# A change to a kernel

A Trainium2 kernel in raw Bass. Each change is traced through the code before it is run; then its result is given, and at the end why.

## The inputs

From the reference program:

~~~python
D_MODEL = 1024
BATCH = 1
SEQ = 1024
DEPTH = 1
POOL_WINDOWS = (2, 4, 8, 16)
N_POOL_GROUPS = len(POOL_WINDOWS)
POOL_GROUP = D_MODEL // 8
POOL_WIDTH = POOL_GROUP * N_POOL_GROUPS
HEAD_DIM = 64
N_HEADS = D_MODEL // HEAD_DIM
N_KV_GROUPS = 2
HEADS_PER_GROUP = N_HEADS // N_KV_GROUPS
ATTN_WIDTH = N_HEADS * HEAD_DIM
N_NSA_BRANCHES = 3
KV_WIDTH = N_NSA_BRANCHES * 2 * N_KV_GROUPS * HEAD_DIM
CMP_BLOCK = 32
CMP_STRIDE = 16
CMP_HIDDEN = 128
SLC_BLOCK = 64
SLC_TOP_N = 8
WINDOW = 512
Q_BLOCK = 32
ROPE_THETA = 10000.0
SCALE = HEAD_DIM ** -0.5
FORCE_BONUS = 1000.0
NEG_INF = -1e30
N_MERGE = 2
OFF_Q = POOL_WIDTH
OFF_KV = OFF_Q + ATTN_WIDTH
OFF_NSA_G = OFF_KV + KV_WIDTH
OFF_MERGE_G = OFF_NSA_G + N_NSA_BRANCHES * N_HEADS
IN_WIDTH = OFF_MERGE_G + N_MERGE * D_MODEL
D_FF = 2752
CONV_WIDTH = 3
EPS = 1e-6
GRID_W = 64
NA_HEAD_DIM = 64
NA_WIDTH = D_MODEL // 2
NA_HEADS = NA_WIDTH // NA_HEAD_DIM
NA_KH = 8
NA_KW = 16
GLA_HEADS = 4
GLA_DK = GLA_DV // 2
def setup_inputs(seed=0):
    out = dict(first_inputs(seed))
    for name, value in second_inputs(seed + 1).items():
        if name != "x":
            out[name + "_2"] = value
    return out
def setup_inputs(seed=0):
    import zlib
    import numpy as np
    out = dict(_drawn_inputs(seed))
    spreads = {}
    factors = {'q_norm_w': 8.0,
     'k_norm_w': 8.0,
     'cmp_b1': 8.0,
     'conv_b': 3.439,
     'ln_mix_g_2': 3.94,
     'na_rpb_2': 193.86,
     'gla_gate_bias_fwd_2': 5.443,
     'gla_gate_bias_bwd_2': 5.61,
     'gla_norm_g_2': 22.239,
     'ln_ff_g_2': 12.552,
     'ln_final_g_2': 21.677}
    for name, (base, spread) in spreads.items():
        noise = np.random.default_rng([zlib.crc32(name.encode()), seed]).standard_normal(out[name].shape)
        drawn = base * np.exp(spread * noise) if base else spread * noise
        out[name] = __import__('jax').numpy.asarray(drawn.astype(out[name].dtype))
    for name, factor in factors.items():
        out[name] = (out[name] * factor).astype(out[name].dtype)
    return out
~~~

## The kernel

This version passes the check below. Parts that the changes do not touch are left out, as marked.

~~~python
import numpy as np
import concourse.bass as bass
from concourse import mybir
from concourse.alu_op_type import AluOpType as ALU
F32 = mybir.dt.float32
F32R = mybir.dt.float32r
ACT = mybir.ActivationFunctionType
AX = mybir.AxisListType
P = 128
T = 1024
D = 1024
KC = D // P
EPS = 1e-6
BIG = 1e30
N_GROUPS, HEAD = 2, 64
N_HEADS = D // HEAD
HPG = N_HEADS // N_GROUPS
N_POOL = 4
CMP_STRIDE, CMP_BLOCK = 16, 32
# ... lines 20 to 24 left out
QT = T // P
N_GATE = 3 * N_HEADS
D_FF1 = 2752
FF1_TILES = -(-D_FF1 // P)
GRID_W, GRID_H = 64, T // 64
NA_HEADS, NA_KH, NA_KW = 8, 8, 16
NA_PAIRS = NA_HEADS // 2
N_DR = 2 * NA_KH - 1
GLA_HEADS, GLA_DK, GLA_DV, GLA_CHUNK = 4, 64, 128, 64
D_FF2 = 4 * D
FF2_TILES = D_FF2 // P
GROUP = 8
# ... lines 37 to 42 left out
U_BR = U_G1 + KC
# ... lines 44 to 60 left out
def build(nc, a, out):
    at = -(-nc.sbuf_base // 32) * 32
    KB = 1024
    def sb(name, shape, offset, dt=F32):
        return nc.alloc_sbuf_tensor_at(name, [P] + list(shape), dt, offset=offset)
    def fix(name, shape, dt=F32):
        nonlocal at
        t = sb(name, shape, at, dt)
        at += -(-int(np.prod(shape)) * 4 // 32) * 32
        return t
    def sem(name):
        return nc.alloc_semaphore(name)
    IDENT = fix("IDENT", [P])
# ... lines 74 to 77 left out
    X_AT = at
    X = fix("X", [KC, T])
    H_AT = at
    HHI = fix("HHI", [KC, T], F32R)
    HLO = fix("HLO", [KC, T], F32R)
    RAW = fix("RAW", [2, KC * P])
    WHI = fix("WHI", [2, KC * P], F32R)
    WLO = fix("WLO", [2, KC * P], F32R)
    R = at
    W_AT = R + 64 * KB
    W = [sb(f"W{i}", [T], W_AT + 4 * KB * i) for i in range(5)]
# ... lines 89 to 97 stand in the diff
    SIN = sb("SIN", [T], R + 60 * KB)
    at = R + 84 * KB
    HEADS_MEAN = fix("HEADS_MEAN", [P])
    ROTATE = fix("ROTATE", [P])
    QK_W = fix("QK_W", [4])
    QS_W = fix("QS_W", [1])
    GATE = fix("GATE", [QT, N_GATE])
# ... lines 105 to 114 left out
    MASK_W = fix("MASK_W", [5 * P])
    ROW_OK = fix("ROW_OK", [1])
    PS = nc.alloc_psum_tensor("PS", [P, 8 * 512], F32)
    PAIR = [PS[:, 0:T], PS[:, T:2 * T]]
    SIDE = [PS[:, 2 * T:3 * T], PS[:, 3 * T:4 * T]]
    assert TOP_N == 8 and WIN == 4 * P
    w_loaded = [sem("w_loaded0"), sem("w_loaded1")]
    w_hi = sem("w_hi")
    w_lo = sem("w_lo")
    job_done = sem("job_done")
# ... lines 125 to 131 left out
        sem(n) for n in ("pool_sum", "pooled_done", "pool_mm", "pool_y", "pool_hi", "pool_lo"))
    sq2_done, ms_done, ln2_done, rst2_done = (
        sem(n) for n in ("sq2_done", "ms_done", "ln2_done", "rst2_done"))
    qn_done, rot_done, rope_done, vt_done, v_done = (
        sem(n) for n in ("qn_done", "rot_done", "rope_done", "vt_done", "v_done"))
# ... lines 137 to 164 left out
    def product(pe, slot, job_slot, hi, lo, kcs=KC, block=0, ready=None):
# ... lines 166 to 193 left out
    def pe_unit(pe, u, hi, lo, ready=None, outs=1):
        pe.wait_ge(w_lo, u + 1)
        for o in range(outs):
            j = jobs_before(u) + o
            if j >= 2:
                pe.wait_ge(evacuated, j - 1)
            product(pe, u % 2, j % 2, hi, lo, KC // outs, o * (KC // outs), ready)
    h_hi = lambda k: HHI[:, k, :]
    h_lo = lambda k: HLO[:, k, :]
# ... lines 203 to 224 left out
        for first, src in ((True, ACC), (False, SQ[1])):
# ... lines 226 to 230 left out
    def act_rstd(act, n):
        act.wait_ge(mean_done, n + 1)
        nc.scalar.activation(LN_B[:, :], SIDE[0], ACT.Ln, bias=EPS_T[:, 0:1]).then_inc(ln_done, 1)
        act.wait_ge(ln_done, n + 1)
        nc.scalar.activation(RSTD[:, :], LN_B[:, :], ACT.Exp, scale=-0.5).then_inc(rstd_done, 1)
    def dve_hf(dve, n, x, k):
# ... lines 237 to 239 left out
        nc.vector.scalar_tensor_tensor(HF[k % 2][:, :], x[:, k, :], NORM_W[:, n, k:k + 1], RSTD[:, :],
                                       ALU.mult, ALU.mult).then_inc(hf_done, 1)
    def dve_norm(dve, n, x):
        dve.wait_ge(rstd_done, n + 1)
        dve_hf(dve, n, x, 0)
        for k in range(KC):
            if k + 1 < KC:
                dve_hf(dve, n, x, k + 1)
            dve.wait_ge(hhi_done, 8 * n + k + 1)
            nc.vector.tensor_tensor(HLO[:, k, :], HF[k % 2][:, :], HHI[:, k, :].bitcast(F32),
                                    ALU.subtract).then_inc(h_ready, 1)
    def act_norm_hi(act, n):
        for k in range(KC):
# ... lines 253 to 259 stand in the diff
        return N_GATE if i == 2 else P
    def act_z1_step(act, u):
        if u < U_MIX:
            act_split(act, u + 2)
        v = u - 1
        if v in ROPE:
            r = ROPE.index(v)
            act.wait_ge(ms_done, r + 1)
            nc.scalar.activation(W[2][:, :], SIDE[0], ACT.Ln, bias=EPS_T[:, 0:1]).then_inc(ln2_done, 1)
# ... lines 269 to 271 left out
            nc.scalar.activation(W[3][:, :], W[2][:, :], ACT.Exp, scale=-0.5).then_inc(rst2_done, 1)
        if v in TURNED:
# ... lines 274 to 276 left out
            src = SIDE[0][:, 0:QT * n].rearrange("p (t c) -> p t c", c=n)
            if i == 2:
                nc.scalar.activation(GATE[:, :, :], src, ACT.Sigmoid).then_inc(v_done, 1)
            else:
                nc.scalar.copy((VS, VW)[i][:, :, :], src).then_inc(v_done, 1)
        if U_POOL <= v < U_Q:
# ... lines 283 to 285 left out
            nc.scalar.activation(W[4][:, :], SIDE[0], ACT.Copy, scale=POOL_SC[:, v:v + 1]).then_inc(pool_y, 1)
# ... lines 287 to 308 left out
    def dve_window_sums(dve, g):
        dve.wait_ge(evacuated, g + 1)
        src, n = W[0], 0
        base = g * (g + 1)
        for s in range(g + 1):
# ... lines 314 to 319 left out
            src, n = dst, n + 2
# ... lines 321 to 330 left out
    def seq(dve, ins):
        counts["dve"] += 1
        ins.then_inc(dve_seq, 1)
        dve.wait_ge(dve_seq, counts["dve"])
# ... lines 335 to 422 left out
    def dve_mix(dve):
        for i in range(4):
# ... lines 425 to 427 left out
            for b in range(2):
# ... lines 429 to 435 left out
                nc.vector.tensor_tensor(MP[b][:, :], SG[b][:, :], PAIR[j % 2], ALU.mult).then_inc(evacuated, 1)
    def pool_mix(pool):
# ... lines 438 to 441 left out
        pool.dma_start(CW1[:, :, :, :], a["cw1"].rearrange("v p c h -> p v c h")).then_inc(cw1_in, 16)
# ... lines 443 to 445 left out
    CW1 = sb("CW1", [2, 16, P], X_AT)
    BLK = sb("BLK", [2, 16, N_GROUPS, HEAD], X_AT + 16 * KB)
    HID = sb("HID", [2, P], W_AT + 16 * KB)
    HG = sb("HG", [2, P], W_AT + 17 * KB)
    HT = sb("HT", [P], W_AT + 18 * KB)
# ... lines 451 to 459 stand in the diff
            dve.wait_ge(job_done, jobs_before(U_G1))
            seq(dve, nc.vector.memset(BLK[:, :, :, :, N_CMP:HEAD], 0.0))
        if t < 2:
            kv, src = t, (KCR, VCR)[t]
            for g in range(N_GROUPS):
                rows = slice(HEAD * g, HEAD * g + HEAD)
                tok = src[rows, :].rearrange("p (n c e) -> p n c e", c=8, e=2)
                pos = POS[rows, kv, :].rearrange("p (c e) -> p c e", e=2)
                for e in range(2):
                    for hh in range(2):
                        last = nc.vector.tensor_tensor(
                            BLK[HEAD * e:HEAD * e + HEAD, kv, 8 * hh:8 * hh + 8, g, 0:N_CMP],
# ... lines 472 to 484 stand in the diff
                nc.vector.memset(z[:, :], 0.0)
# ... lines 486 to 491 stand in the diff
            for e in range(2):
                last = nc.vector.tensor_copy(HTV[:, :, e, :], SIDE[1][:, 0:P].rearrange("p (g n) -> p g n", g=2))
            last.then_inc(ht_done, 1)
        if t == 5:
            dve.wait_ge(cmp_mm, 1)
            for g in range(2):
                rows = slice(HEAD * g, HEAD * g + HEAD)
                nc.vector.tensor_copy(KCZ[g][rows, :], SIDE[0][rows, 0:HEAD])
# ... lines 500 to 512 stand in the diff
        if t == 6:
            act_cmp_exp(act, 0)
    def pe_compress(pe, t):
        if t == 2:
            pe.wait_ge(cw1_in, 16)
            for kv in range(2):
                pe.wait_ge(blk_done, kv + 1)
# ... lines 520 to 522 left out
                last.then_inc(hid_mm, 1)
        if t == 4:
            pe.wait_ge(gelu_done, 1)
            for kv in range(2):
                nc.tensor.transpose(SIDE[kv][:, 0:P], HG[:, kv, :], IDENT[:, :]).then_inc(ht_mm, 1)
        if t == 5:
            pe.wait_ge(ht_done, 1)
# ... lines 530 to 534 left out
                                        start=True, stop=True)
            last.then_inc(cmp_mm, 1)
        if t == 6:
            pe.wait_ge(cmp_done, 1)
# ... lines 539 to 548 stand in the diff
    at = W_AT + 10 * KB
# ... lines 550 to 659 stand in the diff
        if c >= 2:
            pe.wait_ge(pt_copied, c - 1)
        for x in range(4):
# ... lines 663 to 702 stand in the diff
        nc.scalar.copy(PCT[s % 2][:, :, :], T_PS[c % 2].rearrange("p (x q) -> p x q", q=P)).then_inc(pt_copied, 1)
# ... lines 704 to 772 stand in the diff
                                ALU.subtract).then_inc(c_shift, 1)
    def dve_cmp_probs(dve, s):
        qt = s // 2
        dve.wait_ge(c_exp, s + 1)
        seq(dve, nc.vector.tensor_reduce(CSUM[:, :], EC[:, :, :], AX.X, ALU.add))
        seq(dve, nc.vector.reciprocal(CINV[:, :], CSUM[:, :]))
        if qt == 0:
            seq(dve, nc.vector.tensor_scalar(CINV[:, :], CINV[:, :], ROW_OK[:, 0:1], None, ALU.mult))
        seq(dve, nc.vector.tensor_tensor(EC[:, :, :], EC[:, :, :],
                                         CINV[:, :].unsqueeze(2).to_broadcast([P, HPG, HEAD]), ALU.mult))
    def dve_cmp_gate(dve, s):
        qt, g = s // 2, s % 2
        if s:
            dve.wait_ge(t_done, c_turned_at[s - 1] + 1)
        gates = GATE[:, qt, 3 * HPG * g:3 * HPG * (g + 1)].rearrange("p (h b) -> p h b", b=3)[:, :, 0]
        nc.vector.tensor_tensor(PCG[:, :, :], EC[:, :, :], gates.unsqueeze(2).to_broadcast([P, HPG, HEAD]),
                                ALU.mult).then_inc(c_gated, 1)
    def dve_select(dve, s):
        qt = s // 2
# ... lines 792 to 797 left out
        seq(dve, nc.vector.match_replace(REP[:, :], TOP[:, :], IMP[:, :], 2 * BIG))
        seq(dve, nc.vector.tensor_scalar(SBIAS[:, :], REP[:, :], BIG, BIG, ALU.is_lt, ALU.mult))
    def dve_select_mask(dve, s):
        qt = s // 2
        m = MSEL[s % 2]
        nb = 2 * (qt + 1)
        seq(dve, nc.vector.tensor_copy(m[:, 0:SLC * nb].rearrange("p (j l) -> p j l", l=SLC),
                                       SBIAS[:, 0:nb].unsqueeze(2).to_broadcast([P, nb, SLC])))
        diag = m[:, P * qt:P * qt + P]
        seq(dve, nc.vector.tensor_tensor(diag, diag, TRI[:, :], ALU.add))
    def dve_cmp_first(dve):
        dve_cmp_shift(dve, 0)
        dve_cmp_probs(dve, 0)
# ... lines 811 to 858 stand in the diff
            pool.wait_ge(s_, 16 * g1_tiles(i))
        for t in range(KC):
            if t >= 2:
                pool.wait_ge(merged_done, t - 1)
# ... lines 863 to 867 left out
    def dve_merge(dve):
        for t in range(KC):
            u = U_BR + t
# ... lines 871 to 876 left out
            nc.vector.tensor_tensor(W[0][:, :], G1L[t % 2][:, :], PAIR[j % 2], ALU.mult).then_inc(evacuated, 1)
            dve.wait_ge(evacuated, j + 1)
            nc.vector.tensor_tensor(W[0][:, :], W[0][:, :], M0L[t % 2][:, :], ALU.add).then_inc(merged_done, 1)
# ... lines 880 to 900 left out
    HID_HI = sb("HID_HI", [GROUP, T], R, F32R)
    HID_LO = sb("HID_LO", [GROUP, T], R + 32 * KB, F32R)
    CG, CV, GV = W[0], W[1], W[2]
    aff_done, tap_done, silu_done, gv_done, hid_hi, hid_lo = (
        sem(n) for n in ("aff_done", "tap_done", "silu_done", "gv_done", "hid_hi", "hid_lo"))
# ... lines 906 to 915 left out
    def pe_unit_at(pe, u, more, hi, lo, kcs=KC, ready=None):
# ... lines 917 to 922 left out
    def act_ff1_conv(act, u, more, q):
        for b in range(2):
# ... lines 925 to 929 left out
            nc.scalar.activation((CG, CV)[b][:, :], PAIR[jobs_before(u + b) % 2], ACT.Identity,
                                 scale=tap[:, 2:3], bias=tap[:, 3:4]).then_inc(aff_done, 1)
# ... lines 932 to 936 left out
    def dve_ff1_conv(dve, u, more, q):
        for b in range(2):
            dve_split_at(dve, u + b + 2, more)
            j = jobs_before(u + b)
            ps, c, tap = PAIR[j % 2], (CG, CV)[b], tap_of(q, b)
# ... lines 942 to 955 left out
    def pe_ff1(pe):
        hi, lo = (lambda k: HID_HI[:, k, :]), (lambda k: HID_LO[:, k, :])
# ... lines 958 to 1024 left out
    at = W_AT + 17 * KB + 512
    NMIN, NSUM, NINV = fix("NMIN", [2]), fix("NSUM", [2]), fix("NINV", [2])
    at = R + 84 * KB
# ... lines 1028 to 1041 left out
        for dst, src in const_loads2:
# ... lines 1043 to 1064 left out
    def act_z2(act, units):
        for u in units:
# ... lines 1067 to 1071 left out
            src = PAIR[j % 2]
# ... lines 1073 to 1080 left out
            elif u < U_RG:
                dst = QGD if u < U_KG else KGD
                h0 = 2 * ((u - U_QG) % 2)
                for e in range(2):
                    for half in range(2):
                        rows = slice(64 * half, 64 * half + 64)
                        last = nc.scalar.activation(dst[rows, h0 + e, :], src[64 * e:64 * e + 64, :], ACT.Copy,
                                                    scale=GLA_DK ** -0.5 if dst is QGD else 1.0)
# ... lines 1089 to 1111 left out
        sem(n) for n in ("q_staged", "ns_done", "n_shift", "n_exp", "n_p", "nt_done", "nt_copied", "nv_done",
                         "no_hi", "no_free"))
# ... lines 1114 to 1123 left out
    def pool_na(pool):
# ... lines 1125 to 1128 left out
        for n in range(NA_N):
# ... lines 1130 to 1132 left out
            for e in range(2):
                rows = slice(64 * e, 64 * e + 64)
                nc.gpsimd.tensor_copy(QST[n % 2][rows, 64 * e:64 * e + 64],
                                      QA[rows, hp, GRID_W * r:GRID_W * r + GRID_W]).then_inc(q_staged, 1)
    def pe_na(pe):
        pe.wait_ge(v2_done, 4)
        pe.wait_ge(evacuated, jobs_before(U_GLA))
        def scores(n):
# ... lines 1141 to 1170 left out
    def act_na(act):
        def exp(n):
            p, at0 = na_at(n)[3:5]
            act.wait_ge(n_shift, n + 1)
            nc.scalar.activation(p[:, at0:at0 + 512], p[:, at0:at0 + 512], ACT.Exp, scale=-1.0,
                                 bias=NMIN[:, n % 2:n % 2 + 1], accum_out=NSUM[:, n % 2:n % 2 + 1]).then_inc(n_exp, 1)
        def out_hi(n):
# ... lines 1178 to 1181 left out
            for e in range(2):
                rows = slice(64 * e, 64 * e + 64)
# ... lines 1184 to 1201 left out
    def dve_na(dve):
# ... lines 1203 to 1227 left out
        def out_lo(n):
            hp, r = na_at(n)[0:2]
            dve.wait_ge(no_hi, n + 1)
            for e in range(2):
                rows, cols = slice(64 * e, 64 * e + 64), slice(GRID_W * r, GRID_W * r + GRID_W)
# ... lines 1233 to 1246 left out
    QGD = sb("QGD", [GLA_HEADS, T], R)
# ... lines 1248 to 1268 left out
        sem(n) for n in ("gl_mm", "gl_abs", "gl_exp", "gl_ln", "gl_min", "gl_la", "gl_scan",
                         "gl_e1", "gl_e2", "gl_exps", "gl_q", "gl_a", "gl_am", "gl_kt", "gl_kdt",
                         "gl_c", "gl_s", "gl_o", "gl_sq", "gl_ms", "gl_rs", "gl_y", "gl_hi",
                         "gl_lo", "gl_root"))
# ... lines 1273 to 1288 left out
    def pe_gla(pe):
        pe.wait_ge(evacuated, jobs_before(U_WOUT))
        pe.wait_ge(v2_done, 8)
        for h in range(GLA_HEADS):
# ... lines 1293 to 1301 left out
            for c in range(N_CH):
                rows = slice(64 * (c % 2), 64 * (c % 2) + 64)
# ... lines 1304 to 1307 left out
            for m in range(2):
# ... lines 1309 to 1313 left out
                for d in range(2):
                    rows = slice(64 * d, 64 * d + 64)
# ... lines 1316 to 1375 left out
    fwd, bwd, both = slice(0, 64), slice(64, P), slice(0, P)
# ... lines 1377 to 1530 left out
    def pe_ff2(pe):
        hi, lo = (lambda k: HID2_HI[:, k, :]), (lambda k: HID2_LO[:, k, :])
# ... lines 1533 to 1558 left out
    def _(sp):
        for k in range(KC):
            sp.dma_start(X[:, k, :], a["x"][k]).then_inc(x_in[k], 16)
            if k == 2:
                for dst, src in const_loads[:N_FIRST]:
                    sp.dma_start(dst, src).then_inc(consts[0], 16)
        for slot in range(2):
            sp.dma_start(RAW[:, slot, :], a["w"][slot]).then_inc(w_loaded[slot], 16)
        for dst, src in const_loads[N_FIRST:]:
            sp.dma_start(dst, src).then_inc(consts[1], 16)
# ... lines 1569 to 1577 left out
    @block.gpsimd
    def _(pool):
        pool_mix(pool)
        for s_ in mp_out:
# ... lines 1582 to 1587 stand in the diff
        pool_xl(pool)
    @block.scalar
    def _(act):
        for k in range(KC):
# ... lines 1592 to 1658 left out
    def _(pe):
# ... lines 1660 to 1662 left out
        for u in range(U_POOL, U_MIX):
            if u == 0:
                pe_first_units(pe, 0, 0)
            elif u > 1:
                pe_unit(pe, u, h_hi, h_lo)
            pe_z1_side(pe, u)
        for i in range(4):
            for b in range(2):
                pe_unit(pe, U_MIX + 3 * i + b, h_hi, h_lo)
                if i == b == 0:
                    pe_z1_side(pe, U_MIX)
            pe_unit(pe, U_MIX + 3 * i + 2, lambda k: POOL_HI[:, k, :], lambda k: POOL_LO[:, k, :], outs=2)
        for t in range(KC):
# ... lines 1676 to 1684 stand in the diff
        pe_mean(pe, 1)
        pe_ff1(pe)
        pe_mean(pe, 2)
        pe_z2(pe, range(U_NA, U_GLA), norm=2)
# ... lines 1689 to 1695 left out
        for t in range(KC):
            pe_unit(pe, U_WOUT + t, lambda k: (ONA_HI if k < 4 else OG_HI)[:, k % 4, :],
# ... lines 1698 to 1711 left out
def weight_units(x):
# ... lines 1713 to 1724 left out
    branch = x["w_pool_br"][0]
# ... lines 1726 to 1744 left out
    for g in range(FF2_GROUPS):
        first, end = GROUP * g + (2 if g else 0), min(GROUP * g + GROUP + 2, FF2_TILES)
# ... lines 1747 to 1750 left out
def shape_constants():
# ... lines 1752 to 1761 left out
    for m in range(P):
        first = m % HEAD < half
# ... lines 1764 to 1770 left out
    end = np.arange(HEAD) * CMP_STRIDE + CMP_BLOCK - 1
# ... lines 1772 to 1781 left out
    first = np.clip(qc - NA_KW // 2, 0, GRID_W - NA_KW)
# ... lines 1783 to 1789 left out
def layouts(x):
    f32 = np.float32
    col = lambda v: np.ascontiguousarray(v.reshape(-1, P).T)
# ... lines 1793 to 1815 left out
    at = GRID_W - 1 + np.arange(GRID_W)[None, :] - np.arange(GRID_W)[:, None]
# ... lines 1817 to 1840 left out
~~~

## The check

Each version is built for the chip and then run in the instruction-level simulator with its race detector on. The run must end, and the outputs must be finite and agree with the reference within bounds. A version can fail by a data race, a semaphore race, a deadlock, NaN or inf, wrong values, a read of memory that it has not written, or a refusal by the build. The simulator fills memory that was never written with NaN and refuses most reads of bytes that still belong to an earlier tile.

## Change 1, to the kernel above

~~~diff
--- before.py
+++ after.py
@@ -89,9 +89,8 @@
     POOL_HI = sb("POOL_HI", [N_POOL, T], X_AT, F32R)
     POOL_LO = sb("POOL_LO", [N_POOL, T], X_AT + 16 * KB, F32R)
     Q = sb("Q", [HPG, T], R)
-    KS = [sb("KS0", [T], R + 32 * KB), sb("KS1", [T], R + 40 * KB)]
-    KW = [sb("KW0", [T], R + 36 * KB), sb("KW1", [T], R + 44 * KB)]
-    KCR, VCR = KS[1], KW[1]
+    KF = sb("KF", [2, T], R + 32 * KB)
+    KCR, VCR = sb("KCR", [T], R + 40 * KB), sb("VCR", [T], R + 44 * KB)
     VS = sb("VS", [QT, P], R + 48 * KB)
     VW = sb("VW", [QT, P], R + 52 * KB)
     COS = sb("COS", [T], R + 56 * KB)
@@ -253,7 +252,7 @@
             act.wait_ge(hf_done, 8 * n + k + 1)
             nc.scalar.copy(HHI[:, k, :], HF[k % 2][:, :]).then_inc(hhi_done, 1)
     ROPE = [U_Q + j for j in range(HPG)] + [U_KV, U_KV + 2, U_KV + 4]
-    ROPE_DST = [Q[:, j, :] for j in range(HPG)] + [KCR[:, :], KS[0][:, :], KW[0][:, :]]
+    ROPE_DST = [Q[:, j, :] for j in range(HPG)] + [KCR[:, :], KF[:, 0, :], KF[:, 1, :]]
     ROPE_W = [QS_W[:, 0:1]] * HPG + [QK_W[:, 1 + b:2 + b] for b in range(3)]
     TURNED = [U_KV + 3, U_KV + 5, U_NSA]
     def turned_width(i):
@@ -451,9 +450,32 @@
     HTV = sb("HTV", [N_GROUPS, 2, HEAD], W_AT + 18 * KB + 512)
     KCZ = [sb(f"KCZ{g}", [HEAD], W_AT + 8 * KB + 256 * g) for g in range(2)]
     VCZ = [sb(f"VCZ{e}", [P], W_AT + 9 * KB + 512 * e) for e in range(2)]
-    cw1_in, blk_done, hid_mm, hid_done, gelu_done, ht_mm, ht_done, cmp_mm, cmp_done, kz_copied, kz_done = (
+    cw1_in, blk_done, hid_mm, hid_done, gelu_done, ht_mm, ht_done, cmp_mm, cmp_done, k_hi, k_lo, q_hi, q_lo = (
         sem(n) for n in ("cw1_in", "blk_done", "hid_mm", "hid_done", "gelu_done", "ht_mm", "ht_done",
-                         "cmp_mm", "cmp_done", "kz_copied", "kz_done"))
+                         "cmp_mm", "cmp_done", "k_hi", "k_lo", "q_hi", "q_lo"))
+    KHD = [sb(f"KHD{g}", [2, T], X_AT + 16 * KB + 8 * KB * g, F32R) for g in range(N_GROUPS)]
+    KLD = [sb("KLD0", [2, T], R + 56 * KB, F32R), sb("KLD1", [2, T], R + 40 * KB, F32R)]
+    QS = [sb(f"QS{i}", [HPG, P], X_AT + 4 * KB * i, F32R) for i in range(2)]
+    half_of = lambda g: slice(HEAD * g, HEAD * g + HEAD)
+    def act_keys_hi(act, g, other):
+        act.wait_ge(rope_done, len(ROPE))
+        act.wait_ge(hid_mm, 2)
+        nc.scalar.copy(KHD[g][half_of(1 - g if other else g), :, :], KF[half_of(g), :, :]).then_inc(k_hi, 1)
+    def dve_keys_lo(dve, g, other):
+        dve.wait_ge(k_hi, 2)
+        nc.vector.tensor_tensor(KLD[g][half_of(1 - g if other else g), :, :], KF[half_of(g), :, :],
+                                KHD[g][half_of(g), :, :].bitcast(F32), ALU.subtract).then_inc(k_lo, 1)
+    def act_queries_hi(act, s):
+        rows, qt = half_of(s % 2), s // 2
+        act.wait_ge(rope_done, len(ROPE))
+        if s >= 2:
+            act.wait_ge(s_done, 2 * HPG * (s - 1))
+        nc.scalar.copy(QS[s % 2][rows, :, :], Q[rows, :, P * qt:P * qt + P]).then_inc(q_hi, 1)
+    def dve_queries_lo(dve, s):
+        rows, qt = half_of(s % 2), s // 2
+        dve.wait_ge(q_hi, s + 1)
+        nc.vector.tensor_tensor(QS[s % 2][half_of(1 - s % 2), :, :], Q[rows, :, P * qt:P * qt + P],
+                                QS[s % 2][rows, :, :].bitcast(F32), ALU.subtract).then_inc(q_lo, 1)
     def dve_compress(dve, t):
         if t == 0:
             dve.wait_ge(rope_done, len(ROPE))
@@ -472,13 +494,6 @@
                             tok[:, hh:hh + N_CMP, :, e].rearrange("p n c -> p c n"),
                             pos[:, 8 * hh:8 * hh + 8, e].unsqueeze(2).to_broadcast([HEAD, 8, N_CMP]), ALU.add)
             last.then_inc(blk_done, 1)
-        if t == 2:
-            dve.wait_ge(blk_done, 2)
-            nc.vector.memset(KS[1][0:HEAD, :], 0.0)
-            nc.vector.memset(KW[1][0:HEAD, :], 0.0)
-            dve.wait_ge(kz_copied, 2)
-            nc.vector.memset(KS[0][HEAD:P, :], 0.0)
-            nc.vector.memset(KW[0][HEAD:P, :], 0.0).then_inc(kz_done, 1)
         if t == 3:
             dve.wait_ge(mp_out[0], 16 * 4)
             for z in (KCZ[0], KCZ[1], VCZ[0], VCZ[1]):
@@ -486,6 +501,9 @@
             for kv in range(2):
                 dve.wait_ge(hid_mm, kv + 1)
                 nc.vector.tensor_tensor(HID[:, kv, :], SIDE[kv][:, 0:P], B1[:, kv, :], ALU.add).then_inc(hid_done, 1)
+        if t in (4, 5):
+            for g in range(N_GROUPS):
+                dve_keys_lo(dve, g, t == 5)
         if t == 4:
             dve.wait_ge(ht_mm, 2)
             nc.vector.tensor_copy(HT[:, :], SIDE[0][:, 0:P])
@@ -500,13 +518,15 @@
                 last = nc.vector.tensor_copy(VCZ[g][rows, :], SIDE[1][rows, 0:P])
             last.then_inc(cmp_done, 1)
         if t == 6:
+            dve_queries_lo(dve, 0)
             dve.wait_ge(g1_out[2], 16 * g1_tiles(2))
             dve_cmp_first(dve)
     def act_compress(act, t):
-        if t == 2:
-            act.wait_ge(blk_done, 2)
-            nc.scalar.copy(KS[1][HEAD:P, :], KS[0][HEAD:P, :]).then_inc(kz_copied, 1)
-            nc.scalar.copy(KW[1][HEAD:P, :], KW[0][HEAD:P, :]).then_inc(kz_copied, 1)
+        if t in (3, 4):
+            for g in range(N_GROUPS):
+                act_keys_hi(act, g, t == 4)
+        if t == 5:
+            act_queries_hi(act, 0)
         if t == 3:
             act.wait_ge(hid_done, 2)
             nc.scalar.activation(HG[:, :, :], HID[:, :, :], ACT.Gelu_apprx_tanh).then_inc(gelu_done, 1)
@@ -539,10 +559,13 @@
             pe_cmp_scores(pe, 0)
     SEGS = 2 * QT
     HEADS_ALL = SEGS * HPG
-    MSEL = [sb(f"MSEL{i}", [T], X_AT + 4 * KB * i) for i in range(2)]
-    PSEL = [sb(f"PSEL{i}", [T], X_AT + 8 * KB + 4 * KB * i) for i in range(2)]
-    PWIN = [sb(f"PWIN{i}", [5 * P], X_AT + 16 * KB + 2560 * i) for i in range(2)]
-    PT = [sb(f"PT{i}", [4, P], X_AT + 21 * KB + 2 * KB * i) for i in range(4)]
+    PAIRS_ALL = HEADS_ALL // 2
+    PAIRS = HPG // 2
+    MSEL = [sb(f"MSEL{i}", [T], X_AT + 8 * KB + 4 * KB * i) for i in range(2)]
+    P_LONG = [sb(f"P_LONG{i}", [T + 5 * P], H_AT + 6656 * i) for i in range(4)]
+    P_SHORT = [sb(f"P_SHORT{i}", [T], H_AT + 4 * KB * i) for i in range(6)]
+    PT = [sb(f"PT{i}", [4, P], W_AT + 12 * KB + 2 * KB * i) for i in range(4)]
+    O_HI = sb("O_HI", [HPG, T], R, F32R)
     EC = sb("EC", [HPG, HEAD], W_AT)
     PCG = sb("PCG", [HPG, HEAD], W_AT + 2 * KB)
     PCT = [sb(f"PCT{i}", [4, P], W_AT + 4 * KB + 2 * KB * i) for i in range(2)]
@@ -550,110 +573,115 @@
     CMIN, CSUM, CINV = fix("CMIN", [HPG]), fix("CSUM", [HPG]), fix("CINV", [HPG])
     IMPC, IMP, TOP, REP, SBIAS = (fix("IMPC", [HEAD]), fix("IMP", [N_SLC]), fix("TOP", [8]),
                                   fix("REP", [N_SLC]), fix("SBIAS", [N_SLC]))
-    HMIN, HSUM, HINV = fix("HMIN", [2, 2]), fix("HSUM", [2, 2]), fix("HINV", [2, 2])
-    SEL_PS, WIN_PS = PS[:, 0:T], PS[:, T:T + 5 * P]
+    HMIN, HSUM, HINV = fix("HMIN", [8, 2]), fix("HSUM", [8, 2]), fix("HINV", [8, 2])
+    assert at <= W_AT + 12 * KB
     T_PS = [PS[:, 2 * T + 512 * i:2 * T + 512 * i + 512] for i in range(2)]
-    O_PS = PS[:, 3 * T:3 * T + P]
-    C_PS = PS[:, 3 * T + 512:4 * T]
-    s_done, shifted, exp_done, p_done, t_done, pt_copied, pv_done, o_hi, o_free = (
-        sem(n) for n in ("s_done", "shifted", "exp_done", "p_done", "t_done", "pt_copied", "pv_done", "o_hi",
-                         "o_free"))
+    O_PS = [PS[:, 3 * T + 512 * i:3 * T + 512 * i + 2 * P] for i in range(2)]
+    C0_PS = PS[:, 3 * T + 512:4 * T]
+    s_done, shifted, exp_done, inv_done, p_done, t_done, pt_copied, pv_done, o_hi, o_free = (
+        sem(n) for n in ("s_done", "shifted", "exp_done", "inv_done", "p_done", "t_done", "pt_copied", "pv_done",
+                         "o_hi", "o_free"))
     c_mm, c_shift, c_exp, c_gated = (sem(n) for n in ("c_mm", "c_shift", "c_exp", "c_gated"))
     def tiles_of(qt):
         return [(0, k) for k in range(qt + 1)] + [(1, k) for k in range(max(0, qt - 4), qt + 1)]
     def chunks_of(qt):
         t = tiles_of(qt)
-        return [t[i:i + 4] for i in range(0, len(t), 4)]
-    turned_at, used_at, c_turned_at = [], [], []
+        return [t[i:i + 2] for i in range(0, len(t), 2)]
+    def qt_of(m):
+        return m // PAIRS // 2
+    turned_at, used_at, c_turned_at, c_scored_at = [], [], [], [None]
     n_t = n_u = 0
-    for n in range(HEADS_ALL):
-        if n == 0:
+    for m in range(PAIRS_ALL):
+        if m == 0 or (m % PAIRS == 2 and m // PAIRS + 1 < SEGS):
             c_turned_at.append(n_t)
             n_t += 1
-        if n % HPG == 5 and n // HPG + 1 < SEGS:
-            c_turned_at.append(n_t)
+        if m % PAIRS == 0 and m // PAIRS + 1 < SEGS:
+            c_scored_at.append(n_t)
             n_t += 1
         turned_at.append(n_t)
         used_at.append(n_u)
-        n_t += len(chunks_of(n // HPG // 2))
-        n_u += len(chunks_of(n // HPG // 2))
+        n_t += len(chunks_of(qt_of(m)))
+        n_u += len(chunks_of(qt_of(m)))
     turned_at.append(n_t)
     used_at.append(n_u)
     def where(n):
-        s = n // HPG
-        return s, s // 2, s % 2, n % HPG
+        s, pair, e = n // HPG, n % HPG // 2, n % 2
+        return s, s // 2, s % 2, 4 * (pair % 2) + 2 * e + pair // 2
+    def heads_of(m):
+        first = where(2 * m)[3]
+        return slice(first, first + 3, 2)
     N_SHORT = 4 * 2 * HPG
+    PAIRS_SHORT = N_SHORT // 2
     short = lambda n: n < N_SHORT
-    PSEL_S = [sb(f"PSEL_S{i}", [512], X_AT + 8 * KB + 2 * KB * i) for i in range(3)]
-    PWIN_S = [sb(f"PWIN_S{i}", [512], X_AT + (16, 18, 29)[i] * KB) for i in range(3)]
     def probs_of(n, branch):
         if short(n):
-            return (PSEL_S, PWIN_S)[branch][n % 3]
-        return (PSEL, PWIN)[branch][n % 2]
+            return P_SHORT[n % 6][:, 512 * branch:512 * branch + 512]
+        return P_LONG[n % 4][:, T * branch:T * branch + (5 * P if branch else T)]
     def scores_of(n, branch):
-        if short(n):
-            at_n = T * branch + 512 * (n % 2)
-            return PS[:, at_n:at_n + 512]
-        return (SEL_PS, WIN_PS)[branch]
-    def ahead_of(n):
-        if n + 3 < N_SHORT:
-            return n + 3
-        return n + 1 if N_SHORT <= n + 1 < HEADS_ALL else None
+        at_n = T * branch + (512 * (n % 2) if short(n) else 0)
+        return PS[:, at_n:at_n + 512] if short(n) else PS[:, at_n:at_n + (5 * P if branch else T)]
+    def width_of(n, branch):
+        return P * min(where(n)[1] + 1, 5 if branch else QT)
+    def ahead_of(m):
+        if m + 2 < PAIRS_SHORT:
+            return m + 2
+        return m + 1 if PAIRS_SHORT <= m + 1 < PAIRS_ALL else None
+    def waits_for_all(m):
+        return m + 1 == PAIRS_SHORT
+    def exp_after(m, chunks):
+        return [chunks - 1] * 4 if waits_for_all(m) else [min(i, chunks - 1) for i in (1, 1, 2, 3)]
     def pe_scores(pe, n):
         s, qt, g, j = where(n)
-        q = Q[:, j, P * qt:P * qt + P]
-        if not short(n):
-            pe.wait_ge(shifted, 2 * n)
-        elif n >= 2:
-            pe.wait_ge(shifted, 2 * n - 2)
-        k0 = P * max(0, qt - 4)
-        for ps, keys, lo, hi in ((scores_of(n, 0), KS[g], 0, P * qt + P), (scores_of(n, 1), KW[g], k0, P * qt + P)):
+        pe.wait_ge(q_lo, s + 1)
+        for branch in range(2):
+            if not short(n):
+                pe.wait_ge(shifted, 2 * n - 1 + branch)
+            elif n >= 2:
+                pe.wait_ge(shifted, 2 * n - 3 + branch)
+            lo, hi = (P * max(0, qt - 4) if branch else 0), P * qt + P
             for c in range(lo, hi, 512):
-                m = min(512, hi - c)
-                last = nc.tensor.matmul(ps[:, c - lo:c - lo + m], q, keys[:, c:c + m], start=True, stop=True)
+                end = min(c + 512, hi)
+                out = scores_of(n, branch)[:, c - lo:end - lo]
+                nc.tensor.matmul(out, QS[s % 2][:, j, :], KHD[g][:, branch, c:end], start=True, stop=False)
+                last = nc.tensor.matmul(out, QS[s % 2][:, j, :], KLD[g][:, branch, c:end], start=False, stop=True)
             last.then_inc(s_done, 1)
-    def pe_turn(pe, n, i):
-        qt = where(n)[1]
-        c = turned_at[n] + i
+    def pe_turn(pe, m, i):
+        qt = qt_of(m)
+        c = turned_at[m] + i
+        if c >= 2:
+            pe.wait_ge(pt_copied, c - 1)
         for x, (branch, kt) in enumerate(chunks_of(qt)[i]):
-            if (branch, kt) in ((0, 0), (1, max(0, qt - 4))):
-                pe.wait_ge(p_done, 2 * n + branch + 1)
-            if x == 0 and c >= 2:
-                pe.wait_ge(pt_copied, c - 1)
-            src = probs_of(n, branch)
-            col = P * (kt if branch == 0 else kt - max(0, qt - 4))
-            last = nc.tensor.transpose(T_PS[c % 2][:, P * x:P * x + P], src[:, col:col + P], IDENT[:, :])
+            first = max(0, qt - 4) if branch else 0
+            if kt == first:
+                pe.wait_ge(p_done, 4 * m + 3 + branch)
+            for e in range(2):
+                src = probs_of(2 * m + e, branch)[:, P * (kt - first):P * (kt - first) + P]
+                last = nc.tensor.transpose(T_PS[c % 2][:, P * (2 * x + e):P * (2 * x + e) + P], src, IDENT[:, :])
         last.then_inc(t_done, 1)
-    def pe_values(pe, n):
-        s, qt, g, j = where(n)
-        chunks = chunks_of(qt)
-        v = (VS, VW)
-        def use(i):
-            pe.wait_ge(pt_copied, turned_at[n] + i + 1)
-            u = used_at[n] + i
-            for x, (branch, kt) in enumerate(chunks[i]):
-                last = nc.tensor.matmul(O_PS, v[branch][:, kt, :], PT[u % 4][:, x, :], start=False,
-                                        stop=(i == len(chunks) - 1 and x == len(chunks[i]) - 1))
-            last.then_inc(pv_done, 1)
-        if not short(n):
-            pe_turn(pe, n, 0)
+    def pe_use(pe, m, i):
+        chunk = chunks_of(qt_of(m))[i]
+        pe.wait_ge(pt_copied, turned_at[m] + i + 1)
+        u = used_at[m] + i
+        for x, (branch, kt) in enumerate(chunk):
+            last = nc.tensor.matmul(O_PS[m % 2], (VS, VW)[branch][:, kt, :], PT[u % 4][:, 2 * x:2 * x + 2, :],
+                                    start=False, stop=(u + 1 == used_at[m + 1] and x == len(chunk) - 1))
+        last.then_inc(pv_done, 1)
+    def pe_cmp_values(pe, m):
+        s, pair = m // PAIRS, m % PAIRS
         pe.wait_ge(pt_copied, c_turned_at[s] + 1)
-        if n:
-            pe.wait_ge(o_free, n)
-        nc.tensor.matmul(O_PS, VCZ[j % 2][:, :], PCT[s % 2][:, j // 2, :], start=True, stop=False)
-        for i in range(1, len(chunks)):
-            if not short(n):
-                pe_turn(pe, n, i)
-            use(i - 1)
-        use(len(chunks) - 1)
+        if m >= 2:
+            pe.wait_ge(o_free, m - 1)
+        x = 2 * (pair % 2)
+        nc.tensor.matmul(O_PS[m % 2], VCZ[pair // 2][:, :], PCT[s % 2][:, x:x + 2, :], start=True, stop=False)
     def pe_cmp_scores(pe, s):
         qt, g = s // 2, s % 2
         if s:
-            pe.wait_ge(c_shift, s)
+            pe.wait_ge(pt_copied, c_scored_at[s] - 1)
+        out = T_PS[c_scored_at[s] % 2] if s else C0_PS
         for h in range(HPG):
-            last = nc.tensor.matmul(C_PS[:, HEAD * h:HEAD * h + HEAD], Q[:, h, P * qt:P * qt + P], KCZ[g][:, :],
+            last = nc.tensor.matmul(out[:, HEAD * h:HEAD * h + HEAD], Q[:, h, P * qt:P * qt + P], KCZ[g][:, :],
                                     start=True, stop=True)
-        last.then_inc(c_mm, 1)
+        last.then_inc(t_done if s else c_mm, 1)
     def pe_cmp_turn(pe, s):
         c = c_turned_at[s]
         pe.wait_ge(c_gated, s + 1)
@@ -663,40 +691,51 @@
             last = nc.tensor.transpose(T_PS[c % 2][:, P * x:P * x + P], PCG[:, 2 * x:2 * x + 2, :], IDENT[:, :])
         last.then_inc(t_done, 1)
     def pe_attention(pe):
-        pe.wait_ge(kz_done, 1)
+        pe.wait_ge(k_hi, 4)
+        pe.wait_ge(k_lo, 4)
         pe.wait_ge(evacuated, jobs_before(U_BR))
         pe_scores(pe, 0)
         pe_scores(pe, 1)
         pe_cmp_turn(pe, 0)
         pe_scores(pe, 2)
-        pe_turn(pe, 0, 0)
-        for n in range(HEADS_ALL):
-            s, h = n // HPG, n % HPG
-            if ahead_of(n):
-                pe_scores(pe, ahead_of(n))
-            if h == 0 and s + 1 < SEGS:
+        pe_scores(pe, 3)
+        for m in range(PAIRS_ALL):
+            s, ahead, chunks = m // PAIRS, ahead_of(m), len(chunks_of(qt_of(m)))
+            if ahead:
+                pe_scores(pe, 2 * ahead)
+            if m % PAIRS == 0 and s + 1 < SEGS:
                 pe_cmp_scores(pe, s + 1)
-            if h == (4 if short(n) else 5) and s + 1 < SEGS:
+            if m % PAIRS == 2 and s + 1 < SEGS:
                 pe_cmp_turn(pe, s + 1)
-            if short(n + 1):
-                for i in range(len(chunks_of(where(n + 1)[1]))):
-                    pe_turn(pe, n + 1, i)
-            pe_values(pe, n)
+            pe_turn(pe, m, 0)
+            if chunks > 1:
+                pe_turn(pe, m, 1)
+            pe_cmp_values(pe, m)
+            pe_use(pe, m, 0)
+            if ahead and not waits_for_all(m):
+                pe_scores(pe, 2 * ahead + 1)
+            for i in range(1, chunks):
+                if i + 1 < chunks:
+                    pe_turn(pe, m, i + 1)
+                pe_use(pe, m, i)
+            if ahead and waits_for_all(m):
+                pe_scores(pe, 2 * ahead + 1)
     def act_exp(act, n, branch):
-        s, qt, g, j = where(n)
-        w = P * min(qt + 1, 5 if branch else QT)
-        p = probs_of(n, branch)
+        p = probs_of(n, branch)[:, 0:width_of(n, branch)]
         act.wait_ge(shifted, 2 * n + branch + 1)
-        nc.scalar.activation(p[:, 0:w], p[:, 0:w], ACT.Exp, scale=-1.0, bias=HMIN[:, n % 2, branch:branch + 1],
-                             accum_out=HSUM[:, n % 2, branch:branch + 1]).then_inc(exp_done, 1)
-    def act_copy(act, n, i):
-        qt = where(n)[1]
-        c, u, m = turned_at[n] + i, used_at[n] + i, len(chunks_of(qt)[i])
+        nc.scalar.activation(p, p, ACT.Exp, scale=-1.0, bias=HMIN[:, n % 8, branch:branch + 1],
+                             accum_out=HSUM[:, n % 8, branch:branch + 1]).then_inc(exp_done, 1)
+    def act_copy(act, m, i):
+        c, u, n = turned_at[m] + i, used_at[m] + i, 2 * len(chunks_of(qt_of(m))[i])
         act.wait_ge(t_done, c + 1)
         if u >= 4:
             act.wait_ge(pv_done, u - 3)
-        nc.scalar.copy(PT[u % 4][:, 0:m, :], T_PS[c % 2][:, 0:P * m].rearrange("p (x q) -> p x q", q=P))\
+        nc.scalar.copy(PT[u % 4][:, 0:n, :], T_PS[c % 2][:, 0:P * n].rearrange("p (x q) -> p x q", q=P))\
             .then_inc(pt_copied, 1)
+    def act_cmp_scores(act, s):
+        c = c_scored_at[s]
+        act.wait_ge(t_done, c + 1)
+        nc.scalar.copy(EC[:, :, :], T_PS[c % 2].rearrange("p (h n) -> p h n", n=HEAD)).then_inc(pt_copied, 1)
     def act_cmp_copy(act, s):
         c = c_turned_at[s]
         act.wait_ge(t_done, c + 1)
@@ -704,69 +743,67 @@
     def act_cmp_exp(act, s):
         act.wait_ge(c_shift, s + 1)
         nc.scalar.activation(EC[:, :, :], EC[:, :, :], ACT.Exp, scale=-1.0).then_inc(c_exp, 1)
-    def act_out_hi(act, n):
-        s, qt, g, j = where(n)
-        rows = slice(HEAD * g, HEAD * g + HEAD)
-        act.wait_ge(pv_done, used_at[n + 1])
-        nc.scalar.copy(HHI[rows, j, P * qt:P * qt + P], O_PS[rows, :]).then_inc(o_hi, 1)
+    def out_of(tile, m):
+        qt = qt_of(m)
+        return tile[half_of(m // PAIRS % 2), heads_of(m), P * qt:P * qt + P]
+    def o_ps_of(m):
+        return O_PS[m % 2][half_of(m // PAIRS % 2), :].rearrange("p (x q) -> p x q", q=P)
+    def act_out_hi(act, m):
+        act.wait_ge(pv_done, used_at[m + 1])
+        nc.scalar.copy(out_of(O_HI, m), o_ps_of(m)).then_inc(o_hi, 1)
     def act_attention(act):
         for i, s_ in enumerate(g1_out):
             act.wait_ge(s_, 16 * g1_tiles(i))
         act_cmp_copy(act, 0)
-        for n in range(2):
+        for n in range(4):
             act_exp(act, n, 0)
             act_exp(act, n, 1)
-        act_copy(act, 0, 0)
+        for m in range(PAIRS_ALL):
+            s, ahead, chunks = m // PAIRS, ahead_of(m), len(chunks_of(qt_of(m)))
+            if m % PAIRS == 0 and s + 1 < SEGS:
+                act_cmp_scores(act, s + 1)
+                act_queries_hi(act, s + 1)
+            if m % PAIRS == 2 and s + 1 < SEGS:
+                act_cmp_copy(act, s + 1)
+            for i in range(chunks):
+                act_copy(act, m, i)
+                if i == 0 and m:
+                    act_out_hi(act, m - 1)
+                for x, after in enumerate(exp_after(m, chunks)):
+                    if ahead and i == after:
+                        act_exp(act, 2 * ahead + x // 2, x % 2)
+            if m % PAIRS == 0 and s + 1 < SEGS:
+                act_cmp_exp(act, s + 1)
+        act_out_hi(act, PAIRS_ALL - 1)
+    def dve_shift(dve, n, branch):
+        s, w = n // HPG, width_of(n, branch)
+        dve.wait_ge(s_done, 2 * n + branch + 1)
+        before = n - 6 if short(n) else max(n - 4, N_SHORT - 1)
+        if before >= 0:
+            dve.wait_ge(t_done, turned_at[before // 2] + len(chunks_of(qt_of(before // 2))))
+        mask = MASK_W[:, 5 * P - w:5 * P] if branch else MSEL[s % 2][:, 0:w]
+        nc.vector.tensor_tensor_reduce(probs_of(n, branch)[:, 0:w], scores_of(n, branch)[:, 0:w], mask, 1.0, 3e38,
+                                       ALU.add, ALU.min, HMIN[:, n % 8, branch:branch + 1]).then_inc(shifted, 1)
+    def dve_inverse(dve, n):
+        dve.wait_ge(exp_done, 2 * n + 2)
+        nc.vector.reciprocal(HINV[:, n % 8, :], HSUM[:, n % 8, :]).then_inc(inv_done, 1)
+    def pool_probs(pool):
         for n in range(HEADS_ALL):
             s, qt, g, j = where(n)
-            if short(n + 2):
-                act_exp(act, n + 2, 0)
-                act_exp(act, n + 2, 1)
-            if j == (4 if short(n) else 5) and s + 1 < SEGS:
-                act_cmp_copy(act, s + 1)
-            if short(n + 1):
-                for i in range(len(chunks_of(where(n + 1)[1]))):
-                    act_copy(act, n + 1, i)
-            chunks = len(chunks_of(qt))
-            if n == N_SHORT - 1:
-                act_exp(act, n + 1, 0)
-                act_exp(act, n + 1, 1)
-            if short(n):
-                chunks = 0
-            for i in range(chunks):
-                act_copy(act, n, i)
-                if N_SHORT <= n + 1 < HEADS_ALL:
-                    if i == min(1, chunks - 1):
-                        act_exp(act, n + 1, 0)
-                    if i == min(2, chunks - 1):
-                        act_exp(act, n + 1, 1)
-            if j == 1 and s + 1 < SEGS:
-                act_cmp_exp(act, s + 1)
-            act_out_hi(act, n)
-    def dve_shift(dve, n, branch):
-        s, qt, g, j = where(n)
-        w = P * min(qt + 1, 5 if branch else QT)
-        dve.wait_ge(s_done, 2 * n + branch + 1)
-        last = n - 3 if short(n) else max(n - 2, N_SHORT - 1)
-        if last >= 0:
-            dve.wait_ge(t_done, turned_at[last] + len(chunks_of(where(last)[1])))
-        mask = MASK_W[:, 5 * P - w:5 * P] if branch else MSEL[s % 2][:, 0:w]
-        nc.vector.tensor_tensor_reduce(probs_of(n, branch)[:, 0:w], scores_of(n, branch)[:, 0:w], mask, 1.0, 3e38,
-                                       ALU.add, ALU.min, HMIN[:, n % 2, branch:branch + 1]).then_inc(shifted, 1)
-    def dve_probs(dve, n):
-        s, qt, g, j = where(n)
-        dve.wait_ge(exp_done, 2 * n + 2)
-        seq(dve, nc.vector.reciprocal(HINV[:, n % 2, :], HSUM[:, n % 2, :]))
-        for branch in range(2):
-            w = P * min(qt + 1, 5 if branch else QT)
-            p = probs_of(n, branch)
-            col = 3 * (HPG * g + j) + 1 + branch
-            nc.vector.tensor_scalar(p[:, 0:w], p[:, 0:w], HINV[:, n % 2, branch:branch + 1],
-                                    GATE[:, qt, col:col + 1], ALU.mult, ALU.mult).then_inc(p_done, 1)
+            pool.wait_ge(inv_done, n + 1)
+            for branch in range(2):
+                p = probs_of(n, branch)[:, 0:width_of(n, branch)]
+                col = 3 * (HPG * g + j) + 1 + branch
+                nc.gpsimd.tensor_scalar(p, p, HINV[:, n % 8, branch:branch + 1], GATE[:, qt, col:col + 1],
+                                        ALU.mult, ALU.mult).then_inc(p_done, 1)
     def dve_cmp_shift(dve, s):
         qt = s // 2
-        dve.wait_ge(c_mm, s + 1)
-        seq(dve, nc.vector.tensor_tensor(EC[:, :, :], C_PS.rearrange("p (h n) -> p h n", n=HEAD),
+        if s:
+            dve.wait_ge(pt_copied, c_scored_at[s] + 1)
+        else:
+            dve.wait_ge(c_mm, 1)
+        scores = EC[:, :, :] if s else C0_PS.rearrange("p (h n) -> p h n", n=HEAD)
+        seq(dve, nc.vector.tensor_tensor(EC[:, :, :], scores,
                                          MASK_C[:, qt, :].unsqueeze(1).to_broadcast([P, HPG, HEAD]), ALU.add))
         seq(dve, nc.vector.tensor_reduce(CMIN[:, :], EC[:, :, :], AX.X, ALU.min))
         nc.vector.tensor_tensor(EC[:, :, :], EC[:, :, :], CMIN[:, :].unsqueeze(2).to_broadcast([P, HPG, HEAD]),
@@ -811,48 +848,48 @@
         dve_cmp_gate(dve, 0)
         dve_select(dve, 0)
         dve_select_mask(dve, 0)
-    def dve_out_lo(dve, n):
-        s, qt, g, j = where(n)
-        rows = slice(HEAD * g, HEAD * g + HEAD)
-        dve.wait_ge(o_hi, n + 1)
-        nc.vector.tensor_tensor(HLO[rows, j, P * qt:P * qt + P], O_PS[rows, :],
-                                HHI[rows, j, P * qt:P * qt + P].bitcast(F32), ALU.subtract).then_inc(o_free, 1)
+    def dve_out_lo(dve, m):
+        dve.wait_ge(o_hi, m + 1)
+        nc.vector.tensor_tensor(out_of(HLO, m), o_ps_of(m), out_of(O_HI, m).bitcast(F32), ALU.subtract)\
+            .then_inc(o_free, 1)
     def dve_attention(dve):
-        for n in range(2):
+        for n in range(4):
             dve_shift(dve, n, 0)
             dve_shift(dve, n, 1)
-        dve_probs(dve, 0)
-        dve_shift(dve, 2, 0)
-        dve_shift(dve, 2, 1)
-        dve_probs(dve, 1)
-        for n in range(HEADS_ALL):
-            s, qt, g, j = where(n)
-            if short(n + 2):
-                dve_probs(dve, n + 2)
-            if ahead_of(n):
-                dve_shift(dve, ahead_of(n), 0)
-                dve_shift(dve, ahead_of(n), 1)
+            if n:
+                dve_inverse(dve, n - 1)
+        dve_inverse(dve, 3)
+        for m in range(PAIRS_ALL):
+            s, pair, ahead = m // PAIRS, m % PAIRS, ahead_of(m)
+            if ahead:
+                dve_shift(dve, 2 * ahead, 0)
+                dve_shift(dve, 2 * ahead, 1)
             if s + 1 < SEGS:
-                if j == 1:
+                if pair == 0:
+                    dve_queries_lo(dve, s + 1)
                     dve_cmp_shift(dve, s + 1)
-                if j == 2:
+                if pair == 1:
                     dve_cmp_probs(dve, s + 1)
-                if j == 3:
                     dve_cmp_gate(dve, s + 1)
+                if pair == (1 if PAIRS * (s + 1) < PAIRS_SHORT else 2):
                     dve_select(dve, s + 1)
-                if j == 4:
                     dve_select_mask(dve, s + 1)
-            if N_SHORT <= n + 1 < HEADS_ALL:
-                dve_probs(dve, n + 1)
-            dve_out_lo(dve, n)
-    MHI = sb("MHI", [KC, T], R, F32R)
+            if m:
+                dve_out_lo(dve, m - 1)
+            if ahead:
+                dve_shift(dve, 2 * ahead + 1, 0)
+                dve_shift(dve, 2 * ahead + 1, 1)
+                dve_inverse(dve, 2 * ahead)
+                dve_inverse(dve, 2 * ahead + 1)
+        dve_out_lo(dve, PAIRS_ALL - 1)
+    MHI = sb("MHI", [KC, T], H_AT, F32R)
     MLO = sb("MLO", [KC, T], R + 32 * KB, F32R)
     G1L, M0L = [W[1], W[2]], [W[3], W[4]]
     tile_in = [sem("tile_in0"), sem("tile_in1")]
     merged_done, m_hi, m_lo = (sem(n) for n in ("merged_done", "m_hi", "m_lo"))
     x_back = [sem(f"x_back{k}") for k in range(KC)]
     def pool_merge(pool):
-        pool.wait_ge(o_free, HEADS_ALL)
+        pool.wait_ge(o_free, PAIRS_ALL)
         for i in range(2):
             pool.wait_ge(mp_out[i], 64)
         for i, s_ in enumerate(g1_out):
@@ -1582,6 +1619,7 @@
             pool.wait_ge(s_, 64)
         for i, s_ in enumerate(g1_out):
             pool.wait_ge(s_, 16 * g1_tiles(i))
+        pool_probs(pool)
         pool_merge(pool)
         pool_second(pool)
         pool_na(pool)
@@ -1676,9 +1714,9 @@
             pe_unit(pe, U_G1 + t, h_hi, h_lo)
             pe_compress(pe, t)
         pe_attention(pe)
-        pe.wait_ge(o_free, HEADS_ALL)
+        pe.wait_ge(o_free, PAIRS_ALL)
         for t in range(KC):
-            pe_unit(pe, U_BR + t, h_hi, h_lo)
+            pe_unit(pe, U_BR + t, lambda k: O_HI[:, k, :], h_lo)
         for t in range(KC):
             pe_unit(pe, U_WO + t, lambda k: MHI[:, k, :], lambda k: MLO[:, k, :],
                     ready=None if t else lambda k: pe.wait_ge(m_lo, k + 1))
~~~

### Trace

1. Hunks in order.
- KF, KCR, VCR replace KS/KW at R+32 to R+48 KB; ROPE_DST follows.
- New KHD (X_AT+16 KB, 8 KB each), KLD (R+56 KB and R+40 KB), QS (X_AT, 4 KB each); semaphores k_hi, k_lo, q_hi, q_lo.
- dve_compress and act_compress lose the zeroing of KS/KW, gain key and query splits at t=3..6.
- MSEL moves to X_AT+8 KB, probabilities to H_AT, PT to W_AT+12 KB; O_HI overlays Q at R; HMIN/HSUM/HINV get 8 slots.
- O_PS becomes two banks (6, 7), C0_PS stays bank 7; later compressed scores use T_PS (banks 4, 5).
- Heads go in pairs; the scaling moves to Pool (pool_probs); inv_done is new.
- MHI moves to H_AT; U_BR reads O_HI.

2. Key arithmetic. `KHD[g][half_of(1 - g if other else g)...]` fills both halves with K hi, KLD both with K lo; QS holds q hi in half g and q lo in the other. Two matmuls over 128 rows give (hi+lo)·khi + (hi+lo)·klo, the full product. Operands are F32R on both sides and written as F32R by ACT or DVE. The two SBUF inputs of dve_keys_lo start in the same half, which satisfies the quadrant rule in the Trainium skill's VectorE page.

3. Do KHD, KLD and QS overwrite live bytes? KHD covers BLK and QS covers CW1, both read by the hidden-layer matmuls; `act.wait_ge(hid_mm, 2)` at t=3 precedes all ACT writes. KLD1 covers KCR/VCR, read when BLK was built; KLD0 covers COS/SIN. The chain blk_done, hid_mm, k_hi and rope_done orders the DVE writes. dve_keys_lo waits k_hi≥2, exactly the two non-other copies it reads. PE waits k_hi 4 and k_lo 4, so nothing unwritten is read.

4. The removed kz waits go with KS/KW; `pe.wait_ge(kz_done, 1)` is replaced. No printed line keeps those names.

5. QS reuse. act_queries_hi(s+1) waits s_done 16·s, meaning segments through s-1 (16 increments each) are finished; slot (s+1)%2 was last used by s-1. The lo half follows q_hi. PE waits q_lo s+1. For s=1 the wait is skipped because slot 1 is fresh.

6. O_HI over Q: pe_cmp_scores(s+1) reads all partitions of Q, including group 0's rows of the same qt. With s=0 it is issued at m=0 before turn and use; act_out_hi(0) waits pv_done used_at[1], a later PE instruction. The skill's TensorE page says matmuls complete in program order, so the read is over. dve_queries_lo(s) precedes q_lo, hence scores, hence pv_done. Even s+1 lies in another qt column range.

7. Head order. where() gives n=0..7 heads 0,2,4,6,1,3,5,7; heads_of(m) gives {0,2},{4,6},{1,3},{5,7}. pe_cmp_values uses VCZ[pair//2] and PCT x=0,2,0,2: pair 1 is parity 0, PCT 2..3, heads 4,6. Pair 2 is parity 1, PCT 0..1, heads 1,3. Pool's column uses the same j. Consistent.

8. T_PS counting: c is 0 for cmp_turn(0), 1 for cmp_scores(1), 2 for turn(0,0). PE, ACT and the list builder use that order at m%4==0 and m%4==2. Each PE writer waits pt_copied c-1, which covers copy c-2 of the same bank; cmp_scores(1) waits 0. 8·64=512 columns fill one bank, with no accumulation between heads.

9. Score banks. Short n: branch banks 0/1 and 2/3; the wait 2n-3+branch is the shift of n-2. Long n waits 2n-1+branch, the shift of n-1. DVE issues shifts in head order, so counts match. At n=64 the wait is for head 63.

10. O_PS: cmp_values(m) starts with start=True over all 256 columns, later ones start=False; banks alternate, so no clear hits another group. Wait o_free m-1 covers m-2. C0_PS shares bank 7 with O_PS[1]; c_gated in pe_cmp_turn(0) comes after DVE's read.

11. Probability buffers. P_LONG ends at 26624 bytes, below HLO. First write waits s_done, after all G1 matmuls reading HHI. Short n reuses n-6 and waits for that pair's turns; n=64..67 wait pair 31; n=68 waits pair 32. HINV slot n%8: inverse(n+8) follows a shift that waited for turns of n, hence Pool's reads. HSUM reuse follows shifted.

12. PT on W[3] and W[4]: could outgoing DMAs still read there? Pool waits mp_out and g1_out before pool_probs; the first PT copy needs t_done, PE needed p_done 3 and 4, which Pool increments after those waits. Closed. HID, HG, HT are past as well.

13. EC: act_cmp_scores(s+1) writes EC while dve_select(s) might still read it. At m=4s short, PE's scores(2m+4) waited for head 8s+2, shifted at DVE iteration 4s-1, after select at 4s-3. Long: head 8s+1, at 4s-1, after select at 4s-2. Closed.

14. Cycles. m=0: PE scores(4), cmp_scores(1), turn, values, use, scores(5); ACT copies then exps; DVE shift(4), queries, cmp_shift, shift(5). Each needs only earlier work. m=31: `[chunks - 1] * 4` puts the exps after the last copy, and PE issues scores(65) after all turns; DVE's shift(64) waits those turns, whose p_done 128 came from inverses at m=29. m=30 has ahead None. Middle long m: scores(65+) sits after use(m,0), while ACT's exp of the second head is at i=2 or 3, and its DVE shift follows out_lo(m-1), fed by ACT at i=0. Last m=63: ahead None, the tail calls out_hi and out_lo. No cycle.

15. Pool legality: tensor_scalar on SBUF with [P,1] scalars, no PSUM. inv_done follows exp_done 2n+2, covering both branches.

16. MHI at H_AT: BR reads O_HI and HLO, so this is free; pool_merge waits o_free 64. Norm 1 rewrites HHI only after a mean over all WO tiles. Where ACC, SQ and HF sit is left out; nothing printed puts them there.

17. Operand forms: O_PS 2-D against a [P,2,128] moving operand. Element counts agree at 256; the Trainium skill does not say how the builder compares shapes. Semaphores grow by three, with the total unseen.

18. No fault found. The riskiest new access is O_HI written over Q while compressed scores read all its partitions; `act.wait_ge(pv_done, used_at[m + 1])` closes it. The forecast is a pass, with the hidden norm buffers and the builder's shape check as the remaining doubt.

Verdict before the run: it passes the check (chance of passing: 77 in 100).

### Result

The version passed the check. It also gave the right result on a Trainium2 chip.

## Why change 1 passed

A near version failed with a data race:

~~~text
PsumBankConflict: PSUM bank conflict (core 0): Activation READ(PS) and the earlier PE WRITE(PS) both use PSUM bank 6, partitions 0-31, and nothing orders them: the earlier instruction is PE instruction #2050 and engine Activation is only synchronized with PE instructions through #2049.
Prior Instruction I-10907 :  PE Matmult wait:S[pt_copied]>=1 out=[dt.float32@PS_set+3328:[[4096, 128], [1, 256]]] in=[dt.float32@PCT0_127_set+256:[[512, 128], [1, 256]], dt.float32@VCZ0_100_set:[[128, 128], [1, 128]]] start_tensor_calc=True stop_tensor_calc=False tile_size=(128, 128) tile_position=(0, 0) 
[cut]
~~~

From that version to this one (the hunks that bear on the fault; 7 others are left out):

~~~diff
--- before.py
+++ after.py
@@ -577,6 +577,6 @@
     assert at <= W_AT + 12 * KB
     T_PS = [PS[:, 2 * T + 512 * i:2 * T + 512 * i + 512] for i in range(2)]
-    O_PS = [PS[:, 3 * T + 2 * P * i:3 * T + 2 * P * i + 2 * P] for i in range(2)]
-    C_PS = PS[:, 3 * T + 512:4 * T]
+    O_PS = [PS[:, 3 * T + 512 * i:3 * T + 512 * i + 2 * P] for i in range(2)]
+    C0_PS = PS[:, 3 * T + 512:4 * T]
     s_done, shifted, exp_done, inv_done, p_done, t_done, pt_copied, pv_done, o_hi, o_free = (
         sem(n) for n in ("s_done", "shifted", "exp_done", "inv_done", "p_done", "t_done", "pt_copied", "pv_done",
@@ -670,9 +677,10 @@
         qt, g = s // 2, s % 2
         if s:
-            pe.wait_ge(c_shift, s)
+            pe.wait_ge(pt_copied, c_scored_at[s] - 1)
+        out = T_PS[c_scored_at[s] % 2] if s else C0_PS
         for h in range(HPG):
-            last = nc.tensor.matmul(C_PS[:, HEAD * h:HEAD * h + HEAD], Q[:, h, P * qt:P * qt + P], KCZ[g][:, :],
+            last = nc.tensor.matmul(out[:, HEAD * h:HEAD * h + HEAD], Q[:, h, P * qt:P * qt + P], KCZ[g][:, :],
                                     start=True, stop=True)
-        last.then_inc(c_mm, 1)
+        last.then_inc(t_done if s else c_mm, 1)
     def pe_cmp_turn(pe, s):
         c = c_turned_at[s]
@@ -723,4 +733,8 @@
         nc.scalar.copy(PT[u % 4][:, 0:n, :], T_PS[c % 2][:, 0:P * n].rearrange("p (x q) -> p x q", q=P))\
             .then_inc(pt_copied, 1)
+    def act_cmp_scores(act, s):
+        c = c_scored_at[s]
+        act.wait_ge(t_done, c + 1)
+        nc.scalar.copy(EC[:, :, :], T_PS[c % 2].rearrange("p (h n) -> p h n", n=HEAD)).then_inc(pt_copied, 1)
     def act_cmp_copy(act, s):
         c = c_turned_at[s]
@@ -789,6 +799,10 @@
     def dve_cmp_shift(dve, s):
         qt = s // 2
-        dve.wait_ge(c_mm, s + 1)
-        seq(dve, nc.vector.tensor_tensor(EC[:, :, :], C_PS.rearrange("p (h n) -> p h n", n=HEAD),
+        if s:
+            dve.wait_ge(pt_copied, c_scored_at[s] + 1)
+        else:
+            dve.wait_ge(c_mm, 1)
+        scores = EC[:, :, :] if s else C0_PS.rearrange("p (h n) -> p h n", n=HEAD)
+        seq(dve, nc.vector.tensor_tensor(EC[:, :, :], scores,
                                          MASK_C[:, qt, :].unsqueeze(1).to_broadcast([P, HPG, HEAD]), ALU.add))
         seq(dve, nc.vector.tensor_reduce(CMIN[:, :], EC[:, :, :], AX.X, ALU.min))
~~~

The easiest place to break was the pair overlap on PSUM. PE starts `pe_cmp_values(pe, m)` while ACT and DVE still drain pair m-1: ACT issues `act_out_hi(act, m - 1)` after its first copy for m.

In the near version `2 * P * i` put both outputs in bank 6, columns 3072 and 3328. The message shows this: PE #2050 writes `PS_set+3328`, pair 1's slot, and an ACT read of bank 6, likely `act_out_hi` for pair 0, is ordered only through #2049, likely the last transpose of pair 1's turn. The columns are disjoint, but the PSUM page says the hazard goes by bank and quadrant, not by address.

Here `512 * i` gives banks 6 and 7. Pair m meets a reader of its bank only from m-2, and `pe.wait_ge(o_free, m - 1)` orders pair m's first write after both the ACT and the DVE read of m-2.

Bank 7 also held the compressed scores. They now go there only for s = 0, read by DVE before `c_gated`, which `pe_cmp_turn(pe, 0)` awaits. Later ones use `T_PS[c_scored_at[s] % 2]`, copied out by ACT under the `t_done`/`pt_copied` count.

The trace in hindsight. The forecast was right. Step 10 decided it, but only in part: "banks alternate, so no clear hits another group" treats accumulation, and ACT reading pair m-1 while PE writes pair m was never traced as a bank conflict. Step 18 ranked O_HI over Q first instead.

Step 14 is false at "Middle long m: scores(65+) sits after use(m,0)": head 65 is scored at m=31, after all of that pair's turns and uses, and the even heads from 66 on are scored at the top of the iteration, before the turns; the first head scored right after use(m,0) in a long m is 67, at m=32. The order still has no cycle.

Steps 13 and 16 rested partly on left-out lines (the body of `dve_select`, the norm buffers). The result settles the shape and semaphore-space doubts of step 17.

To carry over. When a change double-buffers PSUM outputs so that one engine drains a slot while PE fills the next, compute each slot's 2 KiB bank and check that the two slots, and any other tenant of those banks, are in different banks or ordered by a wait.
